# A change to a kernel

A Trainium2 kernel in raw Bass. Each change is traced through the code before it is run; then its result is given, and at the end why.

## The inputs

From the reference program:

~~~python
D_MODEL = 1024
BATCH = 1
SEQ = 512
DEPTH = 2
DEC_BATCH = 8
DEC_SEQ = 8
PAST_LEN = 2048
PAGE_SIZE = 128
N_EVEN = (DEPTH + 1) // 2
N_ODD = DEPTH // 2
RMS_EPS = 1e-6
D_A = D_MODEL // 2
POOL_WINDOWS = (2, 4, 8, 16)
POOL_GROUP = D_A // len(POOL_WINDOWS)
POOL_HIST = max(POOL_WINDOWS) - 1
H_B = 4
HD_B = 64
D_B = H_B * 2 * HD_B
Q_BLOCK = 128
D_C = D_MODEL // 2
CONV_W = 3
D_WINDOWS = ((128, 1), (512, 4), (2048, 16))
H_DG = 8
HD_D = 64
D_DG = H_DG * HD_D
D_FF = 4 * D_MODEL
D_IN_AB = D_A + 3 * D_B
D_IN_CD = 3 * D_C + 3 * len(D_WINDOWS) * D_DG
D_MIX_AB = D_A + D_B
D_MIX_CD = D_C + D_DG
kernel_name = "hybrid_pool_diffattn_shortconv_dilated_step"
_drawn_inputs = setup_inputs
def setup_inputs(seed: int = 0) -> dict:
    key = jax.random.key(seed)
    ks = jax.random.split(key, 24)
    f32 = jnp.float32
    n_pages = PAST_LEN // PAGE_SIZE
    n_pool = (DEC_BATCH * n_pages * 5) // 4
    def nrm(k, shape, scale=1.0):
        return jax.random.normal(k, shape, f32) * scale
    page_table = jax.random.permutation(ks[0], n_pool)[:DEC_BATCH * n_pages].reshape(DEC_BATCH, n_pages).astype(jnp.int32)
    d_bufs = [nrm(ks[1 + g], (N_ODD, DEC_BATCH, min(w, PAST_LEN), 2, H_DG, HD_D)) for g, (w, _) in enumerate(D_WINDOWS)]
    return {
        'x_prompt': nrm(ks[4], (BATCH, SEQ, D_MODEL)),
        'x_sample': nrm(ks[5], (DEC_BATCH, DEC_SEQ, D_MODEL)),
        'state_a_pool': nrm(ks[6], (N_EVEN, DEC_BATCH, POOL_HIST, D_A)),
        'cache_b_kv': nrm(ks[7], (N_EVEN, n_pool, PAGE_SIZE, 2, H_B, 2 * HD_B)),
        'state_c_conv': nrm(ks[8], (N_ODD, DEC_BATCH, CONV_W - 1, D_C)),
        'cache_d0_kv': d_bufs[0],
        'cache_d1_kv': d_bufs[1],
        'cache_d2_kv': d_bufs[2],
        'page_table': page_table,
        'norm_mix_g': 1.0 + nrm(ks[9], (DEPTH, D_MODEL), 0.05),
        'norm_mlp_g': 1.0 + nrm(ks[10], (DEPTH, D_MODEL), 0.05),
        'norm_out_g': 1.0 + nrm(ks[11], (D_MODEL,), 0.05),
        'w_in_ab': nrm(ks[12], (N_EVEN, D_MODEL, D_IN_AB), D_MODEL ** -0.5),
        'w_out_ab': nrm(ks[13], (N_EVEN, D_MIX_AB, D_MODEL), D_MIX_AB ** -0.5),
        'a_mix': nrm(ks[14], (N_EVEN, len(POOL_WINDOWS), POOL_GROUP, POOL_GROUP), POOL_GROUP ** -0.5),
        'a_scale': 1.0 + nrm(ks[15], (N_EVEN, D_A), 0.1),
        'b_lam': nrm(ks[16], (N_EVEN, 4, HD_B), 0.1),
        'b_subln_g': 1.0 + nrm(ks[17], (N_EVEN, 2 * HD_B), 0.05),
        'w_in_cd': nrm(ks[18], (N_ODD, D_MODEL, D_IN_CD), D_MODEL ** -0.5),
        'w_out_cd': nrm(ks[19], (N_ODD, D_MIX_CD, D_MODEL), D_MIX_CD ** -0.5),
        'c_conv_w': nrm(ks[20], (N_ODD, CONV_W, D_C), CONV_W ** -0.5),
        'w_up': nrm(ks[21], (DEPTH, D_MODEL, D_FF), D_MODEL ** -0.5),
        'w_down': nrm(ks[22], (DEPTH, D_FF, D_MODEL), D_FF ** -0.5),
    }
def setup_inputs(seed=0):
    import zlib
    import numpy as np
    out = dict(_drawn_inputs(seed))
    spreads = {}
    factors = {}
    for name, (base, spread) in spreads.items():
        noise = np.random.default_rng([zlib.crc32(name.encode()), seed]).standard_normal(out[name].shape)
        drawn = base * np.exp(spread * noise) if base else spread * noise
        out[name] = __import__('jax').numpy.asarray(drawn.astype(out[name].dtype))
    for name, factor in factors.items():
        out[name] = (out[name] * factor).astype(out[name].dtype)
    return out
~~~

## The kernel

This version passes the check below. Parts that the changes do not touch are left out, as marked.

~~~python
from contextlib import ExitStack, contextmanager
import numpy as np
import concourse.bass as bass
from concourse import mybir
F32 = mybir.dt.float32
F32R = mybir.dt.float32r
I32 = mybir.dt.int32
ALU = mybir.AluOpType
ACT = mybir.ActivationFunctionType
AX = mybir.AxisListType
ds = bass.ds
P = 128
D = 1024
KT_N = D // P
SEQ, NB, TS = 512, 8, 8
NS = NB * TS
N = SEQ + NS
NH = N // 2
EPS = 1e-6
# ... lines 20 to 30 left out
C = {}
# ... lines 32 to 37 left out
NC_ = (_at + 7) // 8 * 8
# ... lines 39 to 75 left out
class Tally:
    def __init__(self):
        self.n, self.terms = 0, []
    def add(self, k=1):
# ... lines 80 to 96 left out
def build(nc, a):
    with ExitStack() as ctx:
        sem = lambda name: ctx.enter_context(nc.semaphore(name))
        pp = [ctx.enter_context(nc.psum_tensor(f"pp{i}", [P, 1024], F32)) for i in range(4)]
        bank = [pp[i // 2][:, 512 * (i % 2):512 * (i % 2) + 512] for i in range(8)]
        halves = [pp[i][:, :].rearrange("p (h c) -> p h c", h=2)[:, :, 0:NH] for i in range(4)]
        acc = pp[0:2]
# ... lines 104 to 106 left out
        ctx.enter_context(nc.sbuf_tensor("whole_map", [P, total], F32))
# ... lines 108 to 111 left out
        def tiles(t, n, first=0):
# ... lines 113 to 117 left out
        W_TMP = W_PROJ + 16 * N
        W_CONST = W_TMP + 6 * N
        W_G = W_CONST + NC_
# ... lines 121 to 124 left out
        xk = tiles(x, 8)
        ahk, alk, bhk, blk = (tiles(t, 8) for t in (a_hi, a_lo, b_hi, b_lo))
# ... lines 127 to 134 left out
        rnorm = at("rnorm", W_TMP, N)
        r_h = rnorm[:, :].rearrange("p (h c) -> p h c", h=2)
        zbuf = at("zbuf", W_TMP + N, 2 * N)
        sqbuf = at("sqbuf", W_TMP + 3 * N, 2 * N)
        sqsum = at("sqsum", W_TMP + 5 * N, N)
        dummy = at("dummy", total - 8, 1)
        con = at("con", W_CONST, NC_)
        gains = at("gains", W_G, 64)
        cc = lambda n: con[:, C[n][0]:C[n][0] + C[n][1]]
        ident, ones = cc("ident"), cc("ones")
        G_MIX, G_MLP, G_OUT, G_SCALE, G_CONV, G_SUBLN = 0, 16, 32, 40, 44, 56
        W_AX = W_A + 4 * 2048
        W_BH, W_BL = W_B + 4 * N, W_B + KT_N * N + 4 * N
        W_V, W_K, W_Q, W_E = W_S, W_S + 2048, W_S + 3072, W_S + 6144
        W_QST = W_S + 7168
# ... lines 150 to 155 stand in the diff
        v_all = at("v_all", W_V, 2048)[:, :].rearrange("p (c f) -> p c f", c=4)
        k_tok = [at(f"k_tok{i}", W_K + 512 * i, 512) for i in range(2)]
        qkv_s = at("qkv_s", W_Q, 3072)[:, :].rearrange("p (g w) -> p g w", g=3)
# ... lines 159 to 197 left out
        y_feat = at("y_feat", W_A, KT_N * N)
        y_tok = at("y_tok", W_PROJ, 5 * D)[:, :].rearrange("p (t d) -> p t d", d=D)
        y_ps = [pp[3], pp[0], pp[1], pp[3], pp[0]]
        r_tok = rnorm[:, 0:5]
        r_head = rnorm[:, 0:20]
# ... lines 203 to 205 left out
        S_NEG, S_TMP, S_ALPHA, S_SUM, S_RUN, S_REC, S_COMB = 0, 5, 6, 12, 18, 26, 34
        samp0 = at("samp0", W_STAT, 512)
        neg_s, sum_s, alpha_s = stat1[:, 0:32], stat1[:, 32:36], stat1[:, 36:40]
        tmp_s, run_s, rec_s = stat1[:, 40:41], stat1[:, 41:49], stat1[:, 49:57]
        comb_s = stat1[:, 64:320].rearrange("p (b c) -> p b c", b=NB)
        neg1 = stat1[:, 320:416].rearrange("p (g c h) -> p g c h", g=3, c=4)
        sum1 = stat1[:, 416:512].rearrange("p (g c h) -> p g c h", g=3, c=4)
        conv_hist = stat1[:, 512:576].rearrange("p (k b c) -> p k b c", k=4, b=NB)
        s_const, s_x, s_gain, s_lam, s_hist, s_page = (sem(n) for n in
            ("const_loaded", "x_loaded", "gains_loaded", "lam_loaded", "hist_loaded", "pages_loaded"))
        raw_loaded = [sem(f"raw_loaded{i}") for i in range(2)]
        whi_ready, wlo_ready = sem("whi_ready"), sem("wlo_ready")
        tile_done, acc_free = sem("tile_done"), sem("acc_free")
        ahi_ready, a_ready = sem("ahi_ready"), sem("a_ready")
        bhi_ready, b_ready = sem("bhi_ready"), sem("b_ready")
        xsq_ready, sqs_done = sem("xsq_ready"), sem("sqs_done")
# ... lines 222 to 227 stand in the diff
        tk_ps, tv_ps, tk_done, tv_done = (sem(n) for n in ("tk_ps", "tv_ps", "tk_done", "tv_done"))
        kout = [sem(f"kout{i}") for i in range(2)]
        vout = sem("vout")
        q_scaled, qs_saved = sem("q_scaled"), sem("qs_saved")
        hist_ps, hist_done, rows_ps, rows_done, rows_out = (sem(n) for n in
            ("hist_ps", "hist_done", "rows_ps", "rows_done", "rows_out"))
        pm_ready, mix_ps, mix_done = sem("pm_ready"), sem("mix_ps"), sem("mix_done")
        p0_s, p0_m, p0_e, p0_a, p0_t, p0_at, p0_pv, p0_o = (sem(f"p0_{n}") for n in
            ("s", "m", "e", "a", "t", "at", "pv", "o"))
        p1_s, p1_m, p1_e, p1_t, p1_pt, p1_pv, p1_o = (sem(f"p1_{n}") for n in
            ("s", "m", "e", "t", "pt", "pv", "o"))
        sub_sq, sub_ms, sub_v, sub_r, sub_d, sub_b, sub_t = (sem(f"sub_{n}") for n in
            ("sq", "ms", "v", "r", "d", "b", "t"))
        S0 = {n: sem(f"sa0_{n}") for n in
              ("k00", "k01", "k10", "k11", "v00", "v01", "v10", "v11", "q", "kt_ps", "kt_a", "kt_d", "s", "neg", "e",
               "pt_ps", "pt", "o_ps", "o", "fin", "fin_ps", "fin_d")}
        k1_loaded = [sem(f"k1_loaded{i}") for i in range(NK)]
        v1_loaded = [sem(f"v1_loaded{i}") for i in range(NV)]
        s1_q, s1_kt_ps, s1_kt_a, s1_kt_d, s1_s, s1_neg, s1_e, s1_pt_ps, s1_pt, s1_o_ps, s1_o, s1_fin, s1_fin_ps, s1_fin_d = (
            sem(f"s1_{n}") for n in ("q", "kt_ps", "kt_a", "kt_d", "s", "neg", "e", "pt_ps", "pt", "o_ps", "o", "fin",
                                     "fin_ps", "fin_d"))
        x_spilled, od_hi = sem("x_spilled"), sem("od_hi")
        cb_ps, cb_done, cb_low, cb_x, cb_e, cb_s, cb_c, cb_u = (sem(f"cb_{n}") for n in
            ("ps", "done", "low", "x", "e", "s", "c", "u"))
        y_ready, yt_ps, yt_done = sem("y_ready"), sem("yt_ps"), sem("yt_done")
        q_zero, rtok_ready = sem("q_zero"), sem("rtok_ready")
# ... lines 254 to 273 left out
        STEPS = ([(2, b, tuple(range(4 * h, 4 * h + 4))) for b in range(NB) for h in range(2)]
# ... lines 275 to 277 left out
        PAGE_STEP = [n for n in range(N_ST) for _ in STEPS[n][2]]
# ... lines 279 to 323 left out
        def load_page(eng, kv, j):
            g, b, cols = STEPS[PAGE_STEP[j]]
# ... lines 326 to 341 left out
        def _(sp):
# ... lines 343 to 376 left out
            def store_tokens(T, out_p, out_s, g):
                k_buf = k_tok1 if T else k_tok
                for c in range(5):
                    n = 5 * T + c
                    for kv, done in ((0, tk_done), (1, tv_done)):
# ... lines 382 to 384 left out
                        if c < 4:
# ... lines 386 to 389 left out
                            elif g == 0:
                                dst = v
                            elif g == 1:
# ... lines 393 to 395 left out
                        else:
                            src = k_buf[n % 2][0:NS, :] if kv == 0 else v_s[0:NS, g, :]
                            v = out_s[0].rearrange("b t v h e -> b t v (h e)")
# ... lines 399 to 416 stand in the diff
                         a["a_mix"][0].rearrange("g c d -> c g d")).then_inc(s_hist, 16)
            sp.dma_start(pages[0:1, :], a["page_table"].rearrange("(o b) n -> o (b n)", o=1)).then_inc(s_page, 16)
            sp.wait_ge(s_page, 16)
            load_block(sp, 0, 0, 0, 0)
            load_block(sp, 0, 0, 0, 1)
            matrix(w_ab, T_AB, 16, first=1)
# ... lines 423 to 426 left out
            sp.dma_start(a["new_pool_sample"][0][:, 7:15, :], e2[0][NS:P, :]).then_inc(rows_out, 16)
# ... lines 428 to 434 left out
            def cd_unit(n):
                if n < 18:
                    unit(w_cd, 1536 + 1536 * GO[n // 6] + 256 * (n % 6), T_CD // 2 + n, n % 2)
                elif n < 24:
# ... lines 439 to 444 left out
            sp.dma_start(conv_tok[0:16, :], a["state_c_conv"][0].rearrange("b t c -> (b t) c")).then_inc(s_hist, 16)
            sp.wait_ge(tile_done, T_CD)
            for j in range(NK):
                load_page(sp, 0, j)
# ... lines 449 to 455 stand in the diff
            store_tokens(1, a["new_d2_prompt"], a["new_d2_sample"], 2)
            for i in range(36):
# ... lines 458 to 474 left out
            sp.dma_start(a["new_conv_prompt"][0, 0], conv_rows[NS - 2:NS, :]).then_inc(rows_out, 16)
            for j in range(2):
                sp.dma_start(a["new_conv_sample"][0][:, j, :], conv_rows[NS + 6 + j:P:8, :]).then_inc(rows_out, 16)
# ... lines 478 to 480 left out
            for t in range(5):
# ... lines 482 to 484 left out
                else:
                    sp.dma_start(a["y_sample"].rearrange("b t d -> (b t) d"), y_tok[0:NS, t, :]).then_inc(outs[2], 16)
            sp.wait_ge(outs[2], 80)
            sp.wait_ge(rows_out, 80)
            sp.wait_ge(vout, 16 * V_STORES[3])
            for i in range(2):
# ... lines 491 to 503 stand in the diff
                                for h in range(2):
                                    last = pe.matmul(acc_h[s][:, h, :], w[s][:, k, :], m[:, k, NH * h:NH * h + NH],
                                                     start=(at_ == 0 and n == 0),
                                                     stop=(at_ == KT_N - 1 and n == 2))
                        last.then_inc(tile_done, 1)
                        if hook and first and q == 0:
                            hook()
                done = 0
                if peel or n_groups == 1:
                    four(group(0), True)
                    done = 1
                if n_groups - done == 1:
                    four(group(done), done == 0)
                elif n_groups > done:
                    with pe.Fori(done, n_groups) as i:
# ... lines 519 to 525 stand in the diff
                return go
            def mlp(L, t0):
                G0, fa, fb = t0 // 4, 8 * (1 + 2 * L), (8, 48)[L]
                dense(lambda i: i + G0, 2, ahk, alk, a_ready, fa, hook=mean_square(1 + 2 * L), peel=True)
                dense(lambda i: i + (G0 + 2), 2, bhk, blk, b_ready, fb)
                with pe.Fori(1, 4) as c:
                    dense(lambda i: c * 4 + (i + G0), 2, ahk, alk, a_ready, fa)
                    dense(lambda i: c * 4 + (i + (G0 + 2)), 2, bhk, blk, b_ready, c * 8 + fb)
            def token_major(T, k_tiles, v_tiles, g):
                for c in range(5):
                    for kv, (ps, done) in enumerate(((tk_ps, tk_done), (tv_ps, tv_done))):
# ... lines 537 to 539 left out
                        rows = P if c < 4 else NS
# ... lines 541 to 545 left out
            def sample_attention(other_work):
                S = S0
# ... lines 548 to 589 left out
                for b in range(NB):
                    for i in range(NB0):
# ... lines 592 to 595 left out
                        elif b:
# ... lines 597 to 601 left out
            def sample_finish(out, orun, comb, fin, fin_ps):
                pe.wait_ge(fin, 1)
                for b in range(NB):
                    last = pe.matmul(out[:, 32 * b:32 * b + 32], orun[:, P * b:P * b + P], comb[:, b, :],
                                     start=True, stop=True)
# ... lines 607 to 624 stand in the diff
                                    ident[0:120, 0:120])
            last.then_inc(hist_ps, 1)
            pe.wait_ge(acc_free, 2 + T_AB + 4)
            for i in range(4):
                last = pe.transpose(bank[7][:, P * i:P * i + P], pk[:, i, N - P:N], ident)
            last.then_inc(rows_ps, 1)
            dense(lambda i: i + 1, 3, ahk, alk, a_ready, 0)
            pe.wait_ge(acc_free, 2 + T_AB + 16)
# ... lines 633 to 705 left out
            def tile(T, beside_k=None):
                s = T % 2
                pe.wait_ge(wlo_ready, T + 1)
                pe.wait_ge(acc_free, T + 1)
                for k in range(KT_N):
                    if T == T_CD:
                        pe.wait_ge(a_ready, 16 + (k + 1))
# ... lines 713 to 743 left out
            def group_product(pair, bk):
                _, _, _, heads, keys = items1[2 * pair]
                pe.wait_ge(p1_pt, 2 * pair + 2)
                for j, t in enumerate(heads):
                    for k, kc in enumerate(keys):
                        for par in range(2):
                            at_, head = P * (len(keys) * j + k), 2 * t + par
# ... lines 751 to 755 left out
            def prompt_attention(gi):
# ... lines 757 to 767 left out
                first, n_pairs = PAIRS1[gi][0], len(PAIRS1[gi])
# ... lines 769 to 804 left out
            def s_scores(i):
                g, b, cols = STEPS[i]
# ... lines 807 to 821 left out
            def s_weights(i):
                pe.wait_ge(s1_e, i + 1)
                at_least(pe, s1_pt, i)
                for n in range(4):
                    at_ = P * n if i < 24 or n == 0 else P + NS * (n - 1)
                    last = pe.transpose(S1_WT[:, P * n:P * n + P], e_s1[:, at_:at_ + P], ident)
                last.then_inc(s1_pt_ps, 1)
            def s_values(i):
                g, b, cols = STEPS[i]
# ... lines 831 to 851 left out
            def z_rows(n):
                pe.wait_ge(acc_free, 2 + T_CD + 36 + (4, 10)[n])
# ... lines 854 to 886 left out
            for gi in range(4):
                for q in range(12):
                    tile(T_CD + 12 * gi + q, side(12 * (gi - 1) + q) if gi else None)
                    if gi == 0 and q == 0:
                        mean_square(2)()
# ... lines 892 to 894 left out
            dense(lambda i: i + T_OC // 4, 2, bhk, blk, b_ready, 40, peel=True, order=(0, 1, 4, 5, 6, 7, 2, 3))
            mlp(1, T_M1)
            def transpose_result(t):
                rows = P if t < 4 else NS
                if t >= 3:
                    pe.wait_ge(yt_done, t - 2)
                for k in range(KT_N):
                    pe.wait_ge(y_ready, k + 1)
                    last = pe.transpose(y_ps[t][0:rows, P * k:P * k + P],
# ... lines 904 to 910 stand in the diff
                                 start=True, stop=True)
            last = pe.matmul(bank[4][NS:P, 4:5], sqsum[:, SEQ:N], ones[:, 0:1], start=True, stop=True)
            last.then_inc(ms_ready, 1)
            pe.wait_ge(acc_free, 2 + T_END)
# ... lines 915 to 917 left out
        def _(dve):
            steps = Tally()
            def link(ins):
                ins.then_inc(dve_step, 1)
                dve.wait_ge(dve_step, steps.add())
            def split_lo(G, q):
                j = q % 2
                dve.wait_ge(whi_ready, G * 4 + (q + 1))
                dve.tensor_tensor(wlo_v[j], raw_v[q // 2][:, :, j, :], whi_v[j].bitcast(F32),
                                  ALU.subtract).then_inc(wlo_ready, 1)
            def dense(group, n_groups, evac, post=None, peel=False, hook=None, static=False, last=False):
                def four(G, i):
                    for q in range(4):
                        dve.wait_ge(tile_done, G * 4 + (q + 1))
                        if hook and q == 0 and isinstance(i, int) and i == 0:
                            hook()
                        evac(G, i, q)
                        if not (last and q >= 2 and i == n_groups - 1):
                            split_lo(*((G, q + 2) if q < 2 else (G + 1, q - 2)))
                        if post:
                            post(G, i, q)
                done = 0
                while done < n_groups and (static or n_groups - done == 1 or (peel and done == 0)):
                    four(group(done), done)
                    done += 1
                if done < n_groups:
                    with dve.Fori(done, n_groups) as i:
                        four(group(i), i)
            def rms(f):
                def go():
                    dve.wait_ge(ms_ready, f + 1)
                    dve.tensor_scalar(r_h, halves[2], 1.0 / D, EPS, ALU.mult, ALU.add).then_inc(v_ready, 1)
                    dve.wait_ge(sqrt_ready, f + 1)
                    link(dve.reciprocal(rnorm[:, :], rnorm[:, :]))
                return go
            def to_proj(group0=0):
                def evac(G, i, q):
                    dst = proj[:, ds(i * (4 * N) + (4 * group0 + q) * N, N)].rearrange("p (h c) -> p h c", h=2)
                    dve.tensor_tensor(dst, acc_h[q % 2], r_h, ALU.mult).then_inc(acc_free, 1)
                return evac
            def up(G, i, q):
                j = q % 2
                z = zbuf[:, N * j:N * j + N]
                dve.tensor_tensor(z.rearrange("p (h c) -> p h c", h=2), acc_h[j], r_h, ALU.mult).then_inc(acc_free, 1)
                dve.wait_ge(acc_free, G * 4 + (q + 3))
                dve.scalar_tensor_tensor(out=sqbuf[:, N * j:N * j + N], in0=z, scalar=0.0, in1=z, op0=ALU.max,
                                         op1=ALU.mult).then_inc(sq_up, 1)
            def up_post(b0):
                def post(G, i, q):
                    dve.wait_ge(bhi_ready, b0 + i * 4 + (q + 1))
                    at_ = ds(i * (4 * N) + q * N, N)
# ... lines 969 to 971 left out
            def down(G, i, q):
                xt = x[:, ds(i * (4 * N) + q * N, N)].rearrange("p (h c) -> p h c", h=2)
                dve.tensor_tensor(xt, xt, acc_h[q % 2], ALU.add).then_inc(acc_free, 1)
            def fin_post(f, gcol):
                def post(G, i, q):
                    k = 4 * i + q
                    dve.wait_ge(ahi_ready, 8 * f + k + 1)
                    dve.scalar_tensor_tensor(out=alk[:, k, :], in0=xk[:, k, :], scalar=gains[:, gcol + k:gcol + k + 1],
                                             in1=ahk[:, k, :].bitcast(F32), op0=ALU.mult,
                                             op1=ALU.subtract).then_inc(a_ready, 1)
                return post
            def result_post(G, i, q):
                k = 4 * i + q
                dve.wait_ge(acc_free, 2 + T_M1 + 56 + k + 1)
# ... lines 986 to 999 left out
            def token_major(T, g):
                for c in range(5):
# ... lines 1002 to 1004 left out
                    dst, rows = (v_all[:, c, :], P) if c < 4 else (v_s[0:NS, g, :], NS)
                    dve.tensor_copy(dst, bank[6 + c % 2][0:rows, :]).then_inc(tv_done, 1)
            def sample_attention(orun, stat, other_work):
                S = S0
# ... lines 1009 to 1029 left out
                def output(b, i):
# ... lines 1031 to 1040 left out
                    else:
                        link(dve.scalar_tensor_tensor(out=rdst, in0=run, scalar=al, in1=su, op0=ALU.mult, op1=ALU.add))
                        dve.scalar_tensor_tensor(out=odst, in0=ob, scalar=al, in1=pv, op0=ALU.mult,
                                                 op1=ALU.add).then_inc(S["o"], 1)
# ... lines 1045 to 1056 left out
            def sample_finish(orun, stat, o_feat):
                S = S0
# ... lines 1059 to 1061 left out
                link(dve.reciprocal(rec, stat[:, S_RUN:S_RUN + 8]))
                link(dve.tensor_scalar(rec, rec, neglam[:, 1:2], None, ALU.mult))
                dve.tensor_tensor(comb, cc("sel").unsqueeze(1).broadcast_to([P, NB, 32]),
                                  rec.unsqueeze(2).broadcast_to([P, NB, 32]), ALU.mult).then_inc(S["fin"], 1)
                dve.wait_ge(S["fin_ps"], 1)
                for t in range(4):
                    last = dve.tensor_copy(o_feat[:, t, SEQ:N].rearrange("p (b t) -> p b t", b=NB),
# ... lines 1069 to 1085 stand in the diff
            link(dve.tensor_tensor(lt, lv[:, :, 0, :], lv[:, :, 1, :], ALU.mult))
            dve.tensor_reduce(lam_t[:, 128:130], lt, AX.X, ALU.add).then_inc(lam_d, 1)
            dve.wait_ge(lam_e, 1)
            link(dve.tensor_tensor(neglam[:, 0:1], lam_t[:, 131:132], lam_t[:, 130:131], ALU.subtract))
# ... lines 1090 to 1096 stand in the diff
            dve.wait_ge(rows_ps, 1)
            dve.tensor_copy(e2[0][:, :], bank[7]).then_inc(rows_done, 1)
            dense(lambda i: i + 1, 3, to_proj(1))
            dve.wait_ge(acc_free, 2 + T_AB + 16)
# ... lines 1101 to 1114 left out
            def prompt_combine(n):
# ... lines 1116 to 1121 left out
                dve.scalar_tensor_tensor(out=e0, in0=e1, scalar=rs0[:, u, 1:2], in1=e0, op0=ALU.mult,
                                         op1=ALU.add).then_inc(p0_a, 1)
# ... lines 1124 to 1136 left out
            dve.tensor_scalar(r_head, bank[7][:, 0:20], 1.0 / P, EPS, ALU.mult, ALU.add).then_inc(sub_v, 1)
# ... lines 1138 to 1149 left out
            for h in range(4):
                t1 = zbuf[:, N * (h % 2):N * (h % 2) + N]
                dve.wait_ge(sub_b, h + 1)
                dve.scalar_tensor_tensor(out=t1, in0=of0[:, h, :], scalar=gains[:, G_SUBLN:G_SUBLN + 1],
                                         in1=pp[1 + h % 2][:, 0:N], op0=ALU.mult, op1=ALU.mult).then_inc(sub_t, 1)
# ... lines 1155 to 1166 left out
            def evac_streams(q):
# ... lines 1168 to 1174 left out
                project(0, q, dst[:, SEQ:N], a1[:, SEQ - NH:NH], rnorm[:, SEQ:N]).then_inc(acc_free, 1)
            def halves_of(v):
                return v.rearrange("p (h c) -> p h c", h=2)
            def evac_conv(q):
                kind, k = conv_tile(q)
                c, z, y = vt[:, k % 2, :], vt[:, 2 + k % 2, :], pk[:, 12 + k, :]
                if kind == "c":
                    dve.tensor_tensor(halves_of(c), acc_h[q % 2], r_h, ALU.mult).then_inc(acc_free, 1)
                elif kind == "h":
                    dve.tensor_tensor(halves_of(z), acc_h[q % 2], halves_of(c), ALU.mult).then_inc(acc_free, 1)
                else:
                    dve.tensor_tensor(halves_of(y), acc_h[q % 2], halves_of(y), ALU.mult).then_inc(acc_free, 1)
            def gate(q):
                _, k = conv_tile(q)
                c = vt[:, k % 2, :]
                dve.wait_ge(acc_free, 2 + T_CD + 36 + q + 1)
# ... lines 1191 to 1221 left out
            def prompt_attention(gi):
                dve.wait_ge(acc_free, 2 + T_CD + 12 * (gi + 1))
                token_major(1 + gi, GO[gi])
                first, n_pairs = PAIRS1[gi][0], len(PAIRS1[gi])
# ... lines 1226 to 1235 left out
            def s_maximum(i):
# ... lines 1237 to 1252 left out
                else:
                    before = neg_s[:, 8 * (j - 1) + b:8 * (j - 1) + b + 1]
# ... lines 1255 to 1369 left out
            for gi in range(4):
                for q in range(12):
# ... lines 1372 to 1382 left out
                    elif gi < 3:
                        if q == 4:
                            dve.wait_ge(qs_saved, 2 + 2 * gi)
                        project(gi, q, halves_of(dst_tile(gi, q)), acc_h[q % 2], r_h).then_inc(acc_free, 1)
# ... lines 1387 to 1400 left out
            dve.wait_ge(ms_ready, 5)
            dve.tensor_scalar(r_tok, bank[4][:, 0:5], 1.0 / D, EPS, ALU.mult, ALU.add).then_inc(v_ready, 1)
            dve.wait_ge(sqrt_ready, 5)
            dve.reciprocal(r_tok, r_tok).then_inc(rtok_ready, 1)
# ... lines 1405 to 1410 left out
        def _(act):
            def split_hi(G, q, free=True):
                j = q % 2
                if j == 0:
                    act.wait_ge(raw_loaded[q // 2], G * 16 + 16)
                act.activation(whi_v[j], raw_v[q // 2][:, :, j, :], ACT.Copy).then_inc(whi_ready, 1)
            def dense(group, n_groups, post=None, peel=False, hook=None, static=False, last=False):
                def four(G, i):
                    for q in range(4):
                        act.wait_ge(tile_done, G * 4 + (q + 1))
                        if not (last and q >= 2 and i == n_groups - 1):
                            split_hi(*((G, q + 2) if q < 2 else (G + 1, q - 2)))
                        if hook and q == 0 and isinstance(i, int) and i == 0:
                            hook()
                        if post:
                            post(G, i, q)
                done = 0
                while done < n_groups and (static or n_groups - done == 1 or (peel and done == 0)):
                    four(group(done), done)
                    done += 1
                if done < n_groups:
                    with act.Fori(done, n_groups) as i:
                        four(group(i), i)
            def root(f):
                def go():
                    act.wait_ge(v_ready, f + 1)
                    act.activation(rnorm[:, :], rnorm[:, :], ACT.Sqrt).then_inc(sqrt_ready, 1)
                return go
# ... lines 1439 to 1444 left out
            def fin_post(f, gcol, ready, r0, hi=True, square=True):
                def post(G, i, q):
                    k = 4 * i + q
                    act.wait_ge(ready, r0 + k + 1)
                    if hi:
                        act.activation(ahk[:, k, :], xk[:, k, :], ACT.Copy,
# ... lines 1451 to 1458 stand in the diff
                G0, fb = t0 // 4, (8, 48)[L]
                dense(lambda i: i + G0, 2, up_post(32 * L, fb), peel=True, hook=root(1 + 2 * L))
                dense(lambda i: i + (G0 + 2), 2)
                with act.Fori(1, 3) as c:
                    dense(lambda i: c * 4 + (i + G0), 2, up_post(c * 8 + 32 * L, fb))
                    dense(lambda i: c * 4 + (i + (G0 + 2)), 2)
                dense(lambda i: i + (G0 + 12), 2, up_post(24 + 32 * L, fb))
                dense(lambda i: i + (G0 + 14), 2,
                      fin_post(2 + 2 * L, G_MIX + 8, acc_free, 2 + t0 + 56, hi=(L == 0)), static=True, last=(L == 1))
            def token_major(T):
                for c in range(5):
# ... lines 1470 to 1473 left out
                    rows = P if c < 4 else NS
                    act.activation((k_tok1 if T else k_tok)[n % 2][0:rows, :], bank[4 + c % 2][0:rows, :],
                                   ACT.Copy).then_inc(tk_done, 1)
            def sample_attention(stat, other_work):
                S = S0
# ... lines 1479 to 1484 left out
                for b in range(NB):
                    for i in range(NB0):
                        keys_beside(b, i, keys, (0,))
                        neg, w = stat[:, S_NEG + i:S_NEG + i + 1], 512 if i < 4 else NS
                        act.wait_ge(S["neg"], b * NB0 + (i + 1))
                        at_least(act, S["pt_ps"], b * NB0 + i)
                        act.activation(e2[i % 2][:, 0:w], SCORES[:, 0:w], ACT.Exp, bias=neg,
                                       accum_out=stat[:, S_SUM + i:S_SUM + i + 1]).then_inc(S["e"], 1)
# ... lines 1493 to 1496 left out
                        act.wait_ge(S["pt_ps"], b * NB0 + (i + 1))
                        n, rows = len(chunks(i)), P if i < 4 else NS
# ... lines 1499 to 1515 stand in the diff
                    qt, u = s % 4, s % 2
                    nk = P * (qt + 1)
# ... lines 1518 to 1520 left out
                    for m in range(2):
                        last = act.activation(e4[u][m][:, 0:nk], P0_SCORES[:, 512 * m:512 * m + nk], ACT.Exp,
                                              bias=neg0[:, u, m:m + 1], accum_out=sum0[:, u, m:m + 1])
# ... lines 1524 to 1531 left out
            def prompt_work(m):
                beside(m, 1, prompt_stage, 16)
                if 35 <= m < 39:
                    g = m - 35
                    act.wait_ge(mix_ps, g + 1)
                    act.activation(pk[:, g, :].rearrange("p (h c) -> p h c", h=2), halves[2], ACT.Copy,
                                   scale=gains[:, G_SCALE + g:G_SCALE + g + 1]).then_inc(mix_done, 1)
# ... lines 1539 to 1546 left out
            for h in range(4):
                if h >= 2:
                    act.wait_ge(sub_ms, h - 1)
                act.activation(zbuf[:, N * (h % 2):N * (h % 2) + N], of0[:, h, :], ACT.Square).then_inc(sub_sq, 1)
            act.wait_ge(sub_v, 1)
            act.activation(r_head, r_head, ACT.Sqrt).then_inc(sub_r, 1)
            for h in range(4):
                act.wait_ge(sub_t, h + 1)
                act.activation(bhk[:, 4 + h, :], zbuf[:, N * (h % 2):N * (h % 2) + N], ACT.Copy).then_inc(bhi_ready, 1)
# ... lines 1556 to 1573 left out
            def prompt_attention(gi):
                token_major(1 + gi)
                first, n_pairs = PAIRS1[gi][0], len(PAIRS1[gi])
# ... lines 1577 to 1586 left out
            def s_exp(i):
# ... lines 1588 to 1591 left out
                act.activation(e_s1[:, 0:w], S1_SC[:, 0:w], ACT.Exp, bias=neg_at(i),
                               accum_out=sum_s[:, i % 4:i % 4 + 1]).then_inc(s1_e, 1)
                if j:
                    before = neg_s[:, 8 * (j - 1) + b:8 * (j - 1) + b + 1]
# ... lines 1596 to 1604 left out
            def hi(k, src):
                act.activation(bhk[:, k, :], src, ACT.Copy).then_inc(bhi_ready, 1)
            def high_parts():
                act.wait_ge(s1_o_ps, N_ST)
                act.wait_ge(acc_free, 2 + T_CD + 36 + 6)
                for k in range(2):
                    hi(k, pk[:, 12 + k, :])
                for t in range(4):
                    act.wait_ge(cb_u, t + 1)
                    act.activation(bhk[:, 4 + t, 0:SEQ], pk[:, 8 + t, 0:SEQ], ACT.Copy).then_inc(bhi_ready, 1)
                act.wait_ge(acc_free, 2 + T_CD + 36 + 11)
                hi(2, pk[:, 14, :])
                act.wait_ge(s1_fin_d, 1)
                act.activation(bhk[:, 4:8, SEQ:N], pk[:, 8:12, SEQ:N], ACT.Copy).then_inc(od_hi, 1)
# ... lines 1619 to 1644 left out
            act.wait_ge(acc_free, 2 + T_CD + 48)
# ... lines 1646 to 1648 left out
            act.wait_ge(v_ready, 5)
            act.activation(r_tok, r_tok, ACT.Sqrt).then_inc(sqrt_ready, 1)
            act.wait_ge(rtok_ready, 1)
            for t in range(0, 5, 2):
                rows = P if t < 4 else NS
# ... lines 1654 to 1656 left out
                act.activation(y_tok[0:rows, t, :], y_ps[t][0:rows, :], ACT.Copy,
                               scale=r_tok[0:rows, t:t + 1]).then_inc(yt_done, 1)
        @block.gpsimd
        def _(pool):
            steps = Tally()
            def link(ins):
                ins.then_inc(pool_step, 1)
# ... lines 1664 to 1677 stand in the diff
                pool.tensor_copy(k_s[:, g, :, :], pk[:, kb:kb + 4, SEQ:N]).then_inc(qs_saved, 1)
            def stage_queries():
                pool.wait_ge(qs_saved, 2)
# ... lines 1681 to 1702 left out
            def stage_group(e):
                b, gi = e % 8, e // 8
                groups = slice(0, 3) if gi == 2 else slice(GO[gi], GO[gi] + 1)
                if e >= 2:
                    pool.wait_ge(s1_s, last_of(e - 2) + 1)
                for hf in range(2):
                    pool.tensor_copy(q_st1[e % 2][64 * hf:64 * hf + 64, groups, :, 8 * hf:8 * hf + 8],
                                     q_s[64 * hf:64 * hf + 64, groups, :, 8 * b:8 * b + 8]).then_inc(s1_q, 1)
                    pool.wait_ge(s1_q, 2 * e + hf + 1)
            def copy(dst, src):
                pool.dma_start(dst, src).then_inc(outs[3], 16)
# ... lines 1714 to 1720 stand in the diff
            link(pool.memset(pool_a[:, :, 0:16], 0.0))
            pool.wait_ge(hist_done, 1)
            pool.wait_ge(rows_ps, 1)
            for g in range(4):
                w = 2 << g
                u = pk[:, g, 0:SEQ]
                us = pk[:, g, SEQ:N].rearrange("p (b c) -> p b c", b=NB)
# ... lines 1728 to 1763 left out
            pool.memset(q_st1[1], 0.0).then_inc(q_zero, 1)
            pool.wait_ge(q_zero, 2)
            def save_group(gi):
                pool.wait_ge(acc_free, 2 + T_CD + 12 * gi + 8)
# ... lines 1768 to 1774 left out
            def total():
# ... lines 1776 to 1781 left out
                pool.tensor_tensor(low, low, sm[2][0:8, :], ALU.add).then_inc(cb_s, 1)
# ... lines 1783 to 1829 left out
~~~

## The check

Each version is built for the chip and then run in the instruction-level simulator with its race detector on. The run must end, and the outputs must be finite and agree with the reference within bounds. A version can fail by a data race, a semaphore race, a deadlock, NaN or inf, wrong values, a read of memory that it has not written, or a refusal by the build. The simulator fills memory that was never written with NaN and refuses most reads of bytes that still belong to an earlier tile.

## Change 1, to the kernel above

~~~diff
--- before.py
+++ after.py
@@ -150,6 +150,8 @@
         W_STAT = W_TMP + 3 * N
         x_tok = at("x_tok", W_PROJ, 5 * D)[:, :].rearrange("p (t d) -> p t d", d=D)
         gain_rows = at("gain_rows", W_S, P)
+        sums0, r_tok0 = sqsum[:, 0:10].rearrange("p (h t) -> p h t", h=2), sqsum[:, 16:21]
+        square0, diag0 = zbuf[:, 0:512], zbuf[:, 512:512 + N]
         kring = [at("kring0", W_B, 2048), at("kring1", W_A + 2048, 2048)]
         vring = [at("vring0", W_B + KT_N * N, 2048), at("vring1", W_A + 6144, 2048)]
         kring_v, vring_v = ([t[:, :].rearrange("p (g f) -> p g f", g=4) for t in r] for r in (kring, vring))
@@ -222,6 +224,7 @@
         ms_ready, v_ready, sqrt_ready = sem("ms_ready"), sem("v_ready"), sem("sqrt_ready")
         gain_ps, gain_ready, xt_ps, x_ready = sem("gain_ps"), sem("gain_ready"), sem("xt_ps"), sem("x_ready")
         sq_up = sem("sq_up")
+        r0_sums, r0_diag = sem("r0_sums"), sem("r0_diag")
         dve_step, pool_step = sem("dve_step"), sem("pool_step")
         lam_e, lam_d = sem("lam_e"), sem("lam_d")
         outs = [sem(f"outs{i}") for i in range(4)]
@@ -399,18 +402,18 @@
                             dst = v[:, v.shape[1] - TS:, kv, :]
                         sp.dma_start(dst, src).then_inc(kout[n % 2] if kv == 0 else vout, 16)
             w_ab, w_oa = a["w_in_ab"][0], a["w_out_ab"][0]
-            for m, n in enumerate(("norm_mix_g", "norm_mlp_g")):
-                sp.dma_start(gain_rows[16 * m:16 * m + 16, :],
-                             a[n].rearrange("l (k p) -> (l k) p", p=P)).then_inc(s_gain, 16)
-            sp.dma_start(gain_rows[32:40, :], a["norm_out_g"].rearrange("(k p) -> k p", p=P)).then_inc(s_gain, 16)
-            sp.dma_start(gain_rows[40:44, :], a["a_scale"][0].rearrange("(k p) -> k p", p=P)).then_inc(s_gain, 16)
-            sp.dma_start(gain_rows[44:56, :], a["c_conv_w"][0].rearrange("j (k p) -> (j k) p", p=P)).then_inc(s_gain, 16)
-            sp.dma_start(gain_rows[56:57, :], a["b_subln_g"]).then_inc(s_gain, 16)
-            sp.dma_start(con[:, :], a["consts"]).then_inc(s_const, 16)
-            sp.dma_start(x_tok[:, 0:4, :], a["x_prompt"][0].rearrange("(t p) d -> p t d", p=P)).then_inc(s_x, 16)
-            sp.dma_start(x_tok[0:NS, 4, :], a["x_sample"].rearrange("b t d -> (b t) d")).then_inc(s_x, 16)
+            def half_x(h):
+                cols = slice(512 * h, 512 * h + 512)
+                sp.dma_start(x_tok[:, 0:4, cols], a["x_prompt"][0].rearrange("(t p) d -> p t d", p=P)[:, :, cols]
+                             ).then_inc(s_x, 16)
+                sp.dma_start(x_tok[0:NS, 4, cols], a["x_sample"].rearrange("b t d -> (b t) d")[:, cols]
+                             ).then_inc(s_x, 16)
+            sp.dma_start(con[:, 0:P], a["consts"][:, 0:P]).then_inc(s_const, 16)
+            half_x(0)
             unit(w_ab, 0, 0, 0, wait=False)
+            half_x(1)
             unit(w_ab, 256, 1, 1, wait=False)
+            sp.dma_start(con[:, P:NC_], a["consts"][:, P:NC_]).then_inc(s_const, 16)
             sp.dma_start(lam_in[:, :], a["b_lam"][0].rearrange("a d -> (a d)").partition_broadcast(P)).then_inc(s_lam, 16)
             sp.dma_start(hist_tok[0:120, :], a["state_a_pool"][0].rearrange("b t c -> (b t) c")).then_inc(s_hist, 16)
             sp.dma_start(a_mix[:, :].rearrange("p (g d) -> p g d", g=4),
@@ -449,7 +452,7 @@
             for j in range(NV):
                 load_page(sp, 1, j)
             sp.wait_ge(a_ready, 24)
-            sp.wait_ge(xsq_ready, 24)
+            sp.wait_ge(xsq_ready, 16)
             sp.dma_start(a["x_spill"], x[:, :]).then_inc(x_spilled, 16)
             for n in range(2, 8):
                 cd_unit(n)
@@ -491,13 +494,16 @@
                 sp.wait_ge(kout[i], 16 * K_STORES[i])
         @block.tensor
         def _(pe):
-            def dense(group, n_groups, m_hi, m_lo, ready, ready_base, hook=None, peel=False, order=range(KT_N)):
+            def dense(group, n_groups, m_hi, m_lo, ready, ready_base, hook=None, peel=False, order=range(KT_N),
+                      before=None):
                 def four(G, first):
                     for q in range(4):
                         s = q % 2
                         pe.wait_ge(wlo_ready, G * 4 + (q + 1))
                         pe.wait_ge(acc_free, G * 4 + (q + 1))
                         for at_, k in enumerate(order):
+                            if before and first and q == 0:
+                                before(at_)
                             if first and q == 0:
                                 pe.wait_ge(ready, ready_base + (at_ + 1))
                             for n, (w, m) in enumerate(((whi_v, m_hi), (whi_v, m_lo), (wlo_v, m_hi))):
@@ -519,7 +525,7 @@
                         four(group(i), done == 0)
             def mean_square(f):
                 def go():
-                    pe.wait_ge(sqs_done, 8 * (f + 1))
+                    pe.wait_ge(sqs_done, 8 * f)
                     for h in range(2):
                         last = pe.matmul(halves[2][:, h, :], ones, sqsum[:, NH * h:NH * h + NH], start=True, stop=True)
                     last.then_inc(ms_ready, 1)
@@ -607,18 +613,28 @@
                 last.then_inc(fin_ps, 1)
             pe.wait_ge(s_const, 16)
             pe.wait_ge(s_gain, 96)
-            pe.transpose(bank[7][:, 0:57], gain_rows[0:57, :], ident[0:57, 0:57]).then_inc(gain_ps, 1)
-            pe.wait_ge(s_x, 32)
-            for k in range(KT_N):
+            pe.transpose(bank[0][:, 0:57], gain_rows[0:57, :], ident[0:57, 0:57]).then_inc(gain_ps, 1)
+            def transpose_x(k):
+                if k >= KT_N:
+                    return
+                if k % 4 == 0:
+                    pe.wait_ge(s_x, 32 + 8 * k)
                 if k >= 2:
                     pe.wait_ge(x_ready, k - 1)
                 for t in range(5):
                     rows = P if t < 4 else NS
-                    last = pe.transpose(acc[k % 2][:, P * t:P * t + rows], x_tok[0:rows, t, P * k:P * k + P],
+                    last = pe.transpose(pp[2 + k % 2][:, P * t:P * t + rows], x_tok[0:rows, t, P * k:P * k + P],
                                         ident[0:rows, 0:rows])
                 last.then_inc(xt_ps, 1)
-            pe.wait_ge(x_ready, 8)
-            dense(lambda i: i, 1, ahk, alk, a_ready, 0, hook=mean_square(0), peel=True)
+            def token_root():
+                pe.wait_ge(s_const, 32)
+                pe.wait_ge(r0_diag, 1)
+                pe.wait_ge(x_ready, 8)
+                pe.matmul(pp[2][:, 0:SEQ], ones, diag0[:, 0:SEQ], start=True, stop=True)
+                pe.matmul(pp[2][:, SEQ:N], ones[0:NS, :], diag0[0:NS, SEQ:N], start=True, stop=True).then_inc(ms_ready, 1)
+            transpose_x(0)
+            transpose_x(1)
+            dense(lambda i: i, 1, ahk, alk, a_ready, 0, hook=token_root, peel=True, before=lambda k: transpose_x(k + 2))
             pe.wait_ge(s_hist, 32)
             for i in range(4):
                 last = pe.transpose(bank[6][:, P * i:P * i + 120], hist_tok[0:120, P * i:P * i + P],
@@ -904,7 +920,7 @@
                                         y_feat[:, N * k + P * t:N * k + P * t + rows], ident)
                 last.then_inc(yt_ps, 1)
             transpose_result(0)
-            pe.wait_ge(sqs_done, 8 * 5)
+            pe.wait_ge(sqs_done, 8 * 4)
             for t in range(5):
                 rows = P if t < 4 else NS
                 last = pe.matmul(bank[4][0:rows, t:t + 1], sqsum[:, P * t:P * t + rows], ones[:, 0:1],
@@ -1069,17 +1085,34 @@
                                            bank[0][:, 0:256].rearrange("p (b i t) -> p b i t", b=NB, i=4)[:, :, t, :])
                 last.then_inc(S["fin_d"], 1)
             dve.wait_ge(gain_ps, 1)
-            dve.tensor_copy(gains[:, 0:57], bank[7][:, 0:57]).then_inc(gain_ready, 1)
-            dve.wait_ge(s_const, 16)
-            dve.tensor_scalar(dummy[:, :], cc("ones")[:, 0:1], 1.0, None, ALU.mult).then_inc(acc_free, 2)
+            dve.tensor_copy(gains[:, 0:57], bank[0][:, 0:57]).then_inc(gain_ready, 1)
+            dve.wait_ge(gain_ready, 1)
+            dve.tensor_scalar(dummy[:, :], ident[:, 0:1], 1.0, None, ALU.mult).then_inc(acc_free, 2)
             for k in range(KT_N + 1):
                 if k < KT_N:
                     dve.wait_ge(xt_ps, k + 1)
-                    dve.tensor_copy(xk[:, k, :], acc[k % 2][:, 0:N]).then_inc(x_ready, 1)
+                    dve.tensor_copy(xk[:, k, :], pp[2 + k % 2][:, 0:N]).then_inc(x_ready, 1)
                 if k >= 1:
                     fin_post(0, G_MIX)(0, 0, k - 1)
-                if k in (5, 7):
-                    split_lo(0, k // 2 - 2)
+                if k in (2, 5):
+                    split_lo(0, k // 3)
+            def token_root():
+                dve.wait_ge(r0_sums, 10)
+                link(dve.tensor_tensor(r_tok0, sums0[:, 0, :], sums0[:, 1, :], ALU.add))
+                dve.tensor_scalar(r_tok0, r_tok0, 1.0 / D, EPS, ALU.mult, ALU.add).then_inc(v_ready, 1)
+                dve.wait_ge(sqrt_ready, 1)
+                link(dve.reciprocal(r_tok0, r_tok0))
+                dve.tensor_tensor(diag0[:, 0:SEQ].rearrange("p (t n) -> p t n", t=4),
+                                  ident.unsqueeze(1).broadcast_to([P, 4, P]),
+                                  r_tok0[:, 0:4].unsqueeze(2).broadcast_to([P, 4, P]), ALU.mult)
+                dve.tensor_scalar(diag0[0:NS, SEQ:N], ident[0:NS, 0:NS], r_tok0[0:NS, 4:5], None,
+                                  ALU.mult).then_inc(r0_diag, 1)
+            def row_root():
+                dve.wait_ge(ms_ready, 1)
+                link(dve.tensor_copy(rnorm[:, :], pp[2][:, 0:N]))
+            token_root()
+            dense(lambda i: i, 1, to_proj(), peel=True, hook=row_root)
+            dve.wait_ge(s_const, 32)
             dve.wait_ge(s_lam, 16)
             lv = lam_in[:, :].rearrange("p (m s d) -> p m s d", m=2, s=2)
             lt = lam_t[:, 0:128].rearrange("p (m d) -> p m d", m=2)
@@ -1090,7 +1123,6 @@
             link(dve.tensor_scalar(neglam[:, 0:1], neglam[:, 0:1], -LAM_INIT, None, ALU.add))
             link(dve.scalar_tensor_tensor(out=neglam[:, 1:2], in0=cc("m01")[:, 1:2], scalar=neglam[:, 0:1],
                                           in1=cc("m01")[:, 0:1], op0=ALU.mult, op1=ALU.add))
-            dense(lambda i: i, 1, to_proj(), peel=True, hook=rms(0))
             dve.wait_ge(hist_ps, 1)
             dve.tensor_copy(hist_f.rearrange("p g b c -> p g (b c)"),
                             bank[6].rearrange("p (g w) -> p g w", g=4)[:, :, 0:120]).then_inc(hist_done, 1)
@@ -1451,8 +1483,8 @@
                                        scale=gains[:, gcol + k:gcol + k + 1]).then_inc(ahi_ready, 1)
                     if not square:
                         return
-                    if 8 * f + k >= 2:
-                        act.wait_ge(sqs_done, 8 * f + k - 1)
+                    if 8 * f + k >= 10:
+                        act.wait_ge(sqs_done, 8 * f + k - 9)
                     act.activation(zbuf[:, N * (k % 2):N * (k % 2) + N], xk[:, k, :], ACT.Square).then_inc(xsq_ready, 1)
                 return post
             def mlp(L, t0):
@@ -1499,17 +1531,37 @@
                         act.activation(pt_l0[i % 2][0:rows, 0:P * n], WEIGHTS[0:rows, 0:P * n],
                                        ACT.Copy).then_inc(S["pt"], 1)
                         other_work(NB0 * b + i)
+            for m, n in enumerate(("norm_mix_g", "norm_mlp_g")):
+                act.dma_start(gain_rows[16 * m:16 * m + 16, :],
+                              a[n].rearrange("l (k p) -> (l k) p", p=P)).then_inc(s_gain, 16)
+            act.dma_start(gain_rows[32:40, :], a["norm_out_g"].rearrange("(k p) -> k p", p=P)).then_inc(s_gain, 16)
+            act.dma_start(gain_rows[40:44, :], a["a_scale"][0].rearrange("(k p) -> k p", p=P)).then_inc(s_gain, 16)
+            act.dma_start(gain_rows[44:56, :], a["c_conv_w"][0].rearrange("j (k p) -> (j k) p", p=P)).then_inc(s_gain, 16)
+            act.dma_start(gain_rows[56:57, :], a["b_subln_g"]).then_inc(s_gain, 16)
+            def square_x(n):
+                h, t = n // 5, n % 5
+                rows = P if t < 4 else NS
+                if t == 0:
+                    act.wait_ge(s_x, 32 + 32 * h)
+                if n:
+                    act.wait_ge(r0_sums, n)
+                act.activation(square0[0:rows, :], x_tok[0:rows, t, 512 * h:512 * h + 512], ACT.Square,
+                               accum_out=sums0[0:rows, h, t:t + 1]).then_inc(r0_sums, 1)
             act.wait_ge(gain_ready, 1)
-            for k in range(KT_N + 2):
-                if k < KT_N:
-                    fin_post(0, G_MIX, x_ready, 0, square=False)(0, 0, k)
-                if k in (4, 6):
-                    split_hi(0, k // 2 - 2)
-                if k >= 2:
-                    fin_post(0, G_MIX, x_ready, 0, hi=False)(0, 0, k - 2)
+            for k in range(KT_N):
+                fin_post(0, G_MIX, x_ready, 0, square=False)(0, 0, k)
+                if k in (1, 4):
+                    split_hi(0, k // 4)
+                elif k >= 2:
+                    square_x(k - 2 if k < 4 else k - 3)
+            for n in range(5, 10):
+                square_x(n)
+            act.wait_ge(v_ready, 1)
+            act.activation(r_tok0, r_tok0, ACT.Sqrt).then_inc(sqrt_ready, 1)
+            dense(lambda i: i, 1, peel=True)
             act.wait_ge(lam_d, 1)
             act.activation(lam_t[:, 130:132], lam_t[:, 128:130], ACT.Exp).then_inc(lam_e, 1)
-            dense(lambda i: i, 4, peel=True, hook=root(0))
+            dense(lambda i: i + 1, 3)
             token_major(0)
             def prompt_stage(s):
                 if s < 16:
@@ -1664,14 +1716,13 @@
                 pool.wait_ge(pool_step, steps.add())
             def sum_squares(f):
                 for k in range(KT_N):
-                    pool.wait_ge(xsq_ready, 8 * f + k + 1)
+                    pool.wait_ge(xsq_ready, 8 * f + k - 7)
                     src = zbuf[:, N * (k % 2):N * (k % 2) + N]
                     if k == 0:
-                        if f:
-                            pool.wait_ge(ms_ready, f)
+                        pool.wait_ge(ms_ready, f)
                         pool.tensor_copy(sqsum[:, :], src).then_inc(sqs_done, 1)
                     else:
-                        pool.wait_ge(sqs_done, 8 * f + k)
+                        pool.wait_ge(sqs_done, 8 * f + k - 8)
                         pool.tensor_tensor(sqsum[:, :], sqsum[:, :], src, ALU.add).then_inc(sqs_done, 1)
             def save_samples(g, qb, kb):
                 pool.tensor_copy(q_s[:, g, :, :], pk[:, qb:qb + 4, SEQ:N]).then_inc(qs_saved, 1)
@@ -1714,7 +1765,6 @@
             pool.memset(q_st, 0.0).then_inc(q_zero, 1)
             pool.wait_ge(q_zero, 1)
             copy(a["new_pool_sample"][0][:, 0:7, :], a["state_a_pool"][0][:, 8:15, :])
-            sum_squares(0)
             pool.wait_ge(s_page, 16)
             load_block(pool, 1, 0, 0, 0)
             load_block(pool, 1, 0, 0, 1)
~~~

### Trace

1. Hunks in order.
- Names: `sums0`, `r_tok0` are views of `sqsum`; `square0`, `diag0` are views of `zbuf`.
- Semaphores `r0_sums`, `r0_diag` are added.
- SP queue: gain loads leave; consts are split in two on `s_const` (total 32); `x_tok` is loaded as two column halves, four DMAs on `s_x` (total 64).
- SP spill wait: `xsq_ready` 24 becomes 16.
- PE `dense` gains `before`, called per k in the first tile.
- PE `mean_square` waits `8 * f`.
- PE start: gain transpose goes to `bank[0]`; x transposes go to `pp[2 + k % 2]`; only k = 0 and 1 come before `dense`; `token_root` replaces `mean_square(0)`.
- PE final wait is 8 * 4.
- DVE start: copies come from pp[2]/pp[3], `split_lo` runs at k in (2, 5), with `token_root`, `row_root`, and the dense moved ahead of the lambda work.
- ACT: `fin_post` thresholds shift by 8; gain DMAs, `square_x`, the root and `split_hi` at k in (1, 4).
- Pool: `sum_squares` thresholds shift by 8 and call 0 is removed.

2. Constants. The first DMA writes `con[:, 0:P]`, used as `ident`. PE waits `s_const` 16, while the DMA for `con[:, P:NC_]` may already be in flight on the same semaphore. Can another increment meet the wait? The Trainium skill's DMA page states that two DMAs in flight on one semaphore can fill the count before the first has landed. Nothing printed holds the second DMA until PE passes. The same shape exists for `s_x`: `pe.wait_ge(s_x, 32 + 8 * k)` at k = 0 is 32, with half 1 also adding to `s_x`. These remain open as possible semaphore races.

3. Gains. Six DMAs from ACT each add 16 to `s_gain`, and PE waits 96, the whole total. DVE then reads `bank[0][:, 0:57]` after `gain_ps`, and adds 2 to `acc_free` only after `dve.wait_ge(gain_ready, 1)`. Tile 0 writes pp[0] only after `acc_free` 1, so the bank is handed over. DVE's read of `ident[:, 0:1]` follows `gain_ps`, which PE raised after its own `s_const` wait; it rests on the same wait as step 2.

4. PE order at the start, by hand. `transpose_x(0)`: waits `s_x` 32, five transposes into pp[2], `xt_ps` = 1. `transpose_x(1)`: no `x_ready` wait, into pp[3], `xt_ps` = 2. Then `dense(lambda i: i, 1, ..., before=lambda k: transpose_x(k + 2))`. With `peel` true, `four(group(0), True)` runs with G = 0. At q = 0 its first lines are `pe.wait_ge(wlo_ready, G * 4 + (q + 1))`, which is 1, then `pe.wait_ge(acc_free, ...)`, also 1. Only after both does the k loop reach `before(at_)`, whose first call is `transpose_x(2)`. So `xt_ps` = 3 requires `wlo_ready` >= 1.

5. DVE order, by hand. `acc_free` becomes 2. Trip k = 0: `dve.wait_ge(xt_ps, 1)`, copy from pp[2], `x_ready` = 1. Trip k = 1: `xt_ps` 2, copy from pp[3], `x_ready` = 2, then `fin_post(0, G_MIX)(0, 0, 0)`, which waits `ahi_ready` 1. Trip k = 2: the first statement is `dve.wait_ge(xt_ps, k + 1)`, which is 3. After it come the copy, `fin_post` for k - 1 = 1, and only then `if k in (2, 5): split_lo(0, k // 3)`, the call `split_lo(0, 0)` that gives `wlo_ready` = 1.

6. Is there another source for either count? `wlo_ready` is incremented in `split_lo`, a DVE function. Its printed callers are this loop and DVE `dense`, which comes later on the same in-order stream. Nothing earlier in DVE's start calls it: the hunk shows the gain copy, the dummy and the loop without a gap. `xt_ps` is incremented only in `transpose_x`, whose calls are the two direct ones and the `before` hook. So the maximum without the hook is 2, and DVE needs 3. PE waits for `wlo_ready` 1 and DVE waits for `xt_ps` 3, each behind the other.

7. Does the old code show the difference? There all eight transposes stood before `dense`, so `xt_ps` reached 8 with no dependence on `wlo_ready`. The new placement creates the cycle, and no timing removes it, since both waits are unconditional.

8. ACT at that moment. `fin_post` k = 0 and k = 1 finish, as `x_ready` is 2. After k = 1, `split_hi(0, 0)` waits `raw_loaded[0]` 16 and gives `whi_ready` 1. Trip k = 2 waits `x_ready` 3, from DVE's copy in trip 2. ACT therefore stops too and offers no way out. SP's first two units are issued with `wait=False`, so the raw weights are not the missing piece.

9. The token root, briefly. `r0_sums` counts 1 to 10 and each `square_x` waits the previous count, so the reuse of `square0` is ordered. DVE waits 10, and `ms_ready` 1 comes from PE after `r0_diag` 1. The first product into `pp[2][:, 0:SEQ]` is 512 columns, one bank; the second is 64 columns in the next bank. The matmuls wait `x_ready` 8, by which time DVE's copies from pp[2] are done. The first `diag0` write carries no increment, but the later DVE instruction that raises `r0_diag` follows it on the same strict FIFO. None of this is reached.

10. Shifted counts. For f = 1, k = 0, Pool waits `xsq_ready` 0 + 1 - 0, since 8 + 0 - 7 = 1. PE waits `sqs_done` 8 for f = 1. For f = 4 the wait is 32, matching 8 * 4. The spill wait 24 becomes 16, one call fewer. ACT at f = 1, k = 2 waits 8 + 2 - 9 = 1. These agree.

11. Weighing. The shared `s_const` and `s_x` waits are possible semaphore races, and would be met slightly earlier if the detector treats two DMAs of one queue as unordered. The cycle of steps 4 to 6 is certain on every schedule: PE is held at `wlo_ready` 1, DVE at `xt_ps` 3, ACT at `x_ready` 3. The forecast is a deadlock in the opening phase, with the semaphore race as the second candidate.

Verdict before the run: it deadlocks (chance of passing: 2 in 100).

### Result

The version failed with a semaphore race.

~~~text
SemaphoreRace: SP (I-153) increments semaphore 100:const_loaded from 16 to 32 and is not ordered after PE (I-1760)'s wait for it >= 16, which can be met by SP (I-146) (incremented it to 16) and also by this update: on hardware the wait may pass after either.
~~~

## Trying a fix

Step 2 found it: PE's `const_loaded` wait for 16 can be met by SP's second constant DMA, 16 to 32; `s_x` at 32 repeats it. SP must wait before each later load, needing no new semaphore. Steps 4 to 6's cycle needs `split_lo(0, 0)` one trip earlier.

~~~diff
--- before.py
+++ after.py
@@ -412,6 +412,8 @@
             half_x(0)
             unit(w_ab, 0, 0, 0, wait=False)
+            sp.wait_ge(s_x, 32)
             half_x(1)
             unit(w_ab, 256, 1, 1, wait=False)
+            sp.wait_ge(s_const, 16)
             sp.dma_start(con[:, P:NC_], a["consts"][:, P:NC_]).then_inc(s_const, 16)
             sp.dma_start(lam_in[:, :], a["b_lam"][0].rearrange("a d -> (a d)").partition_broadcast(P)).then_inc(s_lam, 16)
@@ -1095,8 +1097,9 @@
                 if k >= 1:
                     fin_post(0, G_MIX)(0, 0, k - 1)
-                if k in (2, 5):
+                if k in (1, 5):
                     split_lo(0, k // 3)
             def token_root():
                 dve.wait_ge(r0_sums, 10)
+                link(dve.memset(sums0[NS:P, :, 4:5], 0.0))
                 link(dve.tensor_tensor(r_tok0, sums0[:, 0, :], sums0[:, 1, :], ALU.add))
                 dve.tensor_scalar(r_tok0, r_tok0, 1.0 / D, EPS, ALU.mult, ALU.add).then_inc(v_ready, 1)
~~~

Both later loads now follow the counted increments. At k = 1 DVE needs only `xt_ps` 2, `ahi_ready` 1 and `whi_ready` 1, so PE reaches `transpose_x(2)`; k = 5 still gives `split_lo(0, 1)`. The memset covers rows 64 to 127 of column 4 of `sums0`, which `square_x` leaves unwritten and `token_root` reads. The remaining risk is the shifted counts and reused columns of left-out lines, none of which the first run reached. A pass is more likely than not. Chance of passing: 77 in 100.

The patched version passed the check.

The pass confirms that the order holds in the simulator; the patched version was not run on a chip. The patch cures the race but adds more order than needed: `half_x(1)` and the second unit now wait for half 0 to land, so that overlap is given up. "SP must wait before each later load" is too strong, since separate semaphores would also do. The `k in (1, 5)` and memset hunks were not tested alone.

## Why change 1 failed

An increment that a wait did not count is safe when it is ordered after that wait, or after the increments that the wait counted. The checker's message asks for the first; the two SP waits supply the second. Before the change, the constants came in one DMA, and the wait for 32 on `s_x` covered the whole total, so no uncounted increment threatened either opening wait.

The second rule is that a producer may not stand behind a wait that its own consumer releases only after it has received what the producer still has to make. All eight transposes once preceded `dense`, so `xt_ps` never depended on `wlo_ready`.

A chip can be harmed. The Trainium skill's DMA page says a DMA's engines finish independently, so two DMAs in flight on one semaphore can fill a count before the first has landed. PE could then transpose with a partly stale `ident`. How often that would happen was not measured.

The trace in hindsight. Step 2 found the pair and the right rule but left it "open as possible". Step 11 then placed it below the deadlock. Step 8 already held the missing fact: the units are issued with `wait=False`, so SP runs on to the second `s_const` increment while PE, DVE and ACT stand still. The order is therefore missing on every schedule, and that race needs no deadlock to be met first.

The cycle of steps 4 to 6 holds in the code, though no run shows it. The patched version lacks it: `split_lo(0, 0)` now comes in trip k = 1, which needs `xt_ps` only up to 2.

Step 9 missed a third fault, which no run shows either. `square_x` writes `sums0[0:rows, h, t:t + 1]` with `NS` = 64 rows at t = 4, yet DVE adds all partitions of `sums0[:, 0, :]` and `sums0[:, 1, :]`. No printed line writes the other 64 rows first. The check refuses such a read, but the printed code uses only rows 0 to 63 of that column of `r_tok0` for `diag0`, so the outputs do not depend on the other rows. The patched version clears them with `dve.memset(sums0[NS:P, :, 4:5], 0.0)`.

To carry over. When one DMA load is split into several on the same semaphore and a consumer waits for less than the total, check what orders each later increment after that wait, or after the increments that it counts. If the issuing queue is never held, rank this race above a deadlock between other engines.
